# A change to a kernel

A Trainium2 kernel in Tile. Each change is traced through the code before it is run; then its result is given, and at the end why.

## The inputs

From the reference program:

~~~python
D_MODEL = 1024
BATCH = 1
SEQ = 1024
DEPTH = 1
N_META = 16
GRID_W = 64
HEAD_DIM = 64
BLOCK = 128
A_HEADS = 4
B_HEADS = 8
NA_ROWS_MAX = 8
NA_COLS = 16
C_HEADS = 8
C_KV_HEADS = 2
WINDOW = 128
T5_BUCKETS = 32
T5_MAX_DIST = 128
D_FF = 2816
N_BRANCH = 3
BRANCH_W = 512
A_COLS = 3 * A_HEADS * 2 * HEAD_DIM
B_COLS = 3 * B_HEADS * HEAD_DIM
C_COLS = (C_HEADS + 2 * C_KV_HEADS) * HEAD_DIM
IN_COLS = A_COLS + B_COLS + C_COLS
EPS = 1e-6
NEG = -1e30
kernel_name = "hybrid_gated_diff_natten_swa_encoder"
_drawn_inputs = setup_inputs
def setup_inputs(seed: int = 0) -> dict:
    key = jax.random.key(seed)
    ks = jax.random.split(key, 24)
    f32 = jnp.float32
    D = D_MODEL
    def nrm(k, shape, scale):
        return jax.random.normal(k, shape, f32) * scale
    def gain(k, shape):
        return 1.0 + 0.05 * jax.random.normal(k, shape, f32)
    return {
        "x": nrm(ks[0], (BATCH, SEQ, D), 1.0),
        "meta_tokens": nrm(ks[1], (N_META, D), 1.0),
        "t5_table": nrm(ks[2], (T5_BUCKETS, A_HEADS + C_HEADS), 0.5),
        "norm_ffn1": gain(ks[3], (DEPTH, D)),
        "w_ffn1_in": nrm(ks[4], (DEPTH, D, 2 * D_FF), D ** -0.5),
        "w_ffn1_out": nrm(ks[5], (DEPTH, D_FF, D), D_FF ** -0.5),
        "norm_mix": gain(ks[6], (DEPTH, D)),
        "w_in": nrm(ks[7], (DEPTH, D, IN_COLS), D ** -0.5),
        "lambda_q1": nrm(ks[8], (DEPTH, HEAD_DIM), 0.1),
        "lambda_k1": nrm(ks[9], (DEPTH, HEAD_DIM), 0.1),
        "lambda_q2": nrm(ks[10], (DEPTH, HEAD_DIM), 0.1),
        "lambda_k2": nrm(ks[11], (DEPTH, HEAD_DIM), 0.1),
        "subln_gain": gain(ks[12], (DEPTH, 2 * HEAD_DIM)),
        "natten_rpb": nrm(ks[13], (DEPTH, B_HEADS, 2 * NA_ROWS_MAX - 1, 2 * NA_COLS - 1), 0.5),
        "sink_logits": nrm(ks[14], (DEPTH, C_HEADS), 0.5),
        "w_branch": nrm(ks[15], (DEPTH, N_BRANCH, BRANCH_W, D), BRANCH_W ** -0.5),
        "w_gate": nrm(ks[16], (DEPTH, N_BRANCH, D, D), D ** -0.5),
        "w_out": nrm(ks[17], (DEPTH, D, D), D ** -0.5),
        "norm_ffn2": gain(ks[18], (DEPTH, D)),
        "w_ffn2_in": nrm(ks[19], (DEPTH, D, 2 * D_FF), D ** -0.5),
        "w_ffn2_out": nrm(ks[20], (DEPTH, D_FF, D), D_FF ** -0.5),
        "final_norm": gain(ks[21], (D,)),
    }
def setup_inputs(seed=0):
    import zlib
    import numpy as np
    out = dict(_drawn_inputs(seed))
    spreads = {}
    factors = {'lambda_k1': 8.0,
     'lambda_q2': 8.0,
     'subln_gain': 3.041,
     'sink_logits': 72.43,
     'norm_ffn2': 3.164}
    for name, (base, spread) in spreads.items():
        noise = np.random.default_rng([zlib.crc32(name.encode()), seed]).standard_normal(out[name].shape)
        drawn = base * np.exp(spread * noise) if base else spread * noise
        out[name] = __import__('jax').numpy.asarray(drawn.astype(out[name].dtype))
    for name, factor in factors.items():
        out[name] = (out[name] * factor).astype(out[name].dtype)
    return out
~~~

## The kernel

This version passes the check below. Parts that the changes do not touch are left out, as marked.

~~~python
import math
from contextlib import ExitStack
import concourse.bass as bass
import concourse.tile as tile
from concourse import mybir
from concourse.masks import make_identity
from concourse._compat import with_exitstack
F32 = mybir.dt.float32
F32R = mybir.dt.float32r
AF = mybir.ActivationFunctionType
ALU = mybir.AluOpType
P = 128
D = 1024
S = 1024
NM = 16
NT = S + NM
KT = D // P
DFF = 2816
NHT = DFF // P
EPS = 1e-6
BIG = 1e30
REL_A = 2064
REL_C = 512
REL_M = 160
NVEC = REL_A + REL_C + REL_M
WB = 128
W1 = NT // 4
W2 = S // 4
SLOT = (0, 1, 3, 4, 5, 6, 2)
class Trunk:
    def __init__(self, ctx, tc, a):
        self.ctx, self.tc, self.nc, self.a = ctx, tc, tc.nc, a
        self.rr = 0
    def setup(self):
        nc, tc, ctx, a = self.nc, self.tc, self.ctx, self.a
        self.cp = ctx.enter_context(tc.tile_pool(name="cp", bufs=1))
        self.pp = ctx.enter_context(tc.tile_pool(name="pp", bufs=1, space=bass.MemoryType.PSUM))
        self.dr = ctx.enter_context(tc.tile_pool(name="dr", bufs=1, space=bass.MemoryType.DRAM))
        cp = self.cp
        self.ident = cp.tile([P, P], F32, name="ident")
        make_identity(nc, self.ident)
        self.ones = cp.tile([P, P], F32, name="ones")
# ... lines 43 to 52 stand in the diff
        nc.vector.memset(self.zero16, 0.0)
        self.onec = cp.tile([P, NM], F32, name="onec")
        nc.vector.memset(self.onec, 1.0)
        self.R = cp.tile([P, NT], F32, name="R")
        self.gT = cp.tile([P, 25], F32, name="gT")
        self.g08 = cp.tile([P, 1], F32, name="g08")
        self.lamc = cp.tile([P, 2], F32, name="lamc")
        self.nsink = cp.tile([P, 8], F32, name="nsink")
        self.t15 = cp.tile([P, 8], F32, name="t15")
        self.h1d = self.dr.tile([KT, P, S], F32, name="h1d")
        self.h2t = self.dr.tile([8, P, D], F32, name="h2t")
        self.opd = self.dr.tile([3, 2, 7, P, 4 * W1], F32, name="opd")
        self.actd = self.dr.tile([NHT, P, S], F32, name="actd")
        self.optd = self.dr.tile([3, 2, 7, P, 1024], F32, name="optd")
        self.yd = self.dr.tile([12, P, S], F32, name="yd")
        self.gd = self.dr.tile([3 * KT, P, S], F32, name="gd")
        self.vecd = self.dr.tile([12, NVEC], F32, name="vecd")
        self.repA = self.dr.tile([P, 4 * REL_A], F32, name="repA")
        self.repC = self.dr.tile([P, 8 * (REL_C + REL_M)], F32, name="repC")
        self.rpbd = self.dr.tile([120, WB], F32, name="rpbd")
        self.repB = self.dr.tile([64, 120 * WB], F32, name="repB")
    BANKS = {"d": 1, "s": 3, "t": 3, "o": 1}
    DT = "stdstost"
    def ps(self, tag):
        return self.pp.tile([P, 512], F32, tag="ps_" + tag, name="ps_" + tag, bufs=self.BANKS[tag])
    def psd(self):
        tag = self.DT[self.rr % len(self.DT)]
        self.rr += 1
        return self.ps(tag)
    def copy_r(self, out, in_, scale=1.0):
        self.nc.scalar.activation(out, in_, AF.Copy, scale=scale)
# ... lines 84 to 88 left out
    def wcols(self, w, col, sub=None, raw=None):
        nc, wp = self.nc, self.wp
        if raw is None:
            raw = wp.tile([P, D], F32, tag="wr", name="wr", bufs=1)
# ... lines 93 to 96 left out
        H, L = (self.up.tile([P, 512], F32R, tag=tag, name=tag, bufs=4) for tag in ("wH", "wL"))
# ... lines 98 to 101 left out
    def dense(self, ps, W, XH, XL, c0, n, nk=KT):
        mm = self.nc.tensor.matmul
        order = self.KORD if nk == KT else range(nk)
        for i, k in enumerate(order):
            H, L = W[k // 4]
            ks = slice(k % 4 * P, (k % 4 + 1) * P)
            mm(ps[:, :n], H[:, ks], XH[k][:, c0:c0 + n], start=(i == 0), stop=False)
            mm(ps[:, :n], H[:, ks], XL[k][:, c0:c0 + n], start=False, stop=False)
            mm(ps[:, :n], L[:, ks], XH[k][:, c0:c0 + n], start=False, stop=(i == nk - 1))
    pre = {}
    def ahead(self, W, col, chunks, tags):
        for (c0, n), tag in zip(chunks, tags):
            self.pre[col, c0] = ps = self.ps(tag)
            self.dense(ps, W, self.uh, self.ul, c0, n)
    def proj(self, box, col, c0, n):
        ps = self.pre.pop((col, c0), None)
        if ps is None:
            ps = self.dps()
            self.dense(ps, box["W"], self.uh, self.ul, c0, n)
        return ps
    def wfirst(self, col):
        W = self.W0.pop(col, None)
        return self.wcols(self.w_in, col, self.sub_pool) if W is None else W
    def new_u(self):
        self.uh = [self.up.tile([P, NT], F32R, tag=f"uh{k}", name=f"uh{k}") for k in range(KT)]
        self.ul = [self.up.tile([P, NT], F32R, tag=f"ul{k}", name=f"ul{k}") for k in range(KT)]
    def split_u(self, k, h, gcol, c0, n):
        g = self.gT[:, gcol + k:gcol + k + 1]
        self.nc.scalar.activation(self.uh[k][:, c0:c0 + n], h, AF.Copy, scale=g)
# ... lines 131 to 137 stand in the diff
            grp = [blocks[i]]
            while i + len(grp) < len(blocks) and len(grp) < 3 and blocks[i + len(grp)][2] == P and grp[0][2] == P:
                grp.append(blocks[i + len(grp)])
            n = grp[0][2]
            w = n * len(grp)
# ... lines 143 to 160 stand in the diff
        while i < len(blocks):
            b, n = blocks[i][0], blocks[i][2]
            k = 1
            while i + k < len(blocks) and blocks[i + k][2] == n:
                k += 1
            cs = slice(b, b + k)
# ... lines 167 to 175 stand in the diff
        for i, n in enumerate(("norm_ffn1", "norm_mix", "norm_ffn2")):
            nc.scalar.dma_start(out=cs[8 * i:8 * i + 8], in_=a[n][0].rearrange("(k p) -> k p", p=P))
        nc.scalar.dma_start(out=cs[24:25], in_=a["subln_gain"])
        pg = self.psd()
        nc.tensor.transpose(pg[:, :25], cs[:25, :], self.ident[:25, :25])
        nc.vector.tensor_copy(self.gT, pg[:, :25])
        nc.vector.tensor_scalar_mul(self.g08, pg[:, 24:25], 1.0 - 0.2)
    def load_x(self, pool, hT, blocks):
        nc, a = self.nc, self.a
        for b, c0, n in blocks:
            p1, th, tl = self.slot_tags(pool, 1, 6 if b == 8 else b % 7)
            xt = p1.tile([P, D], F32, tag=tl, name="xt")
            src = a["meta_tokens"] if b == 8 else a["x"][0, b * P:(b + 1) * P, :]
            nc.sync.dma_start(out=xt[:n], in_=src)
            for kq in range(2):
                ps = self.psd()
                for k in range(4):
                    nc.tensor.transpose(ps[:, k * n:(k + 1) * n], xt[:n, (4 * kq + k) * P:(4 * kq + k + 1) * P],
                                        self.ident[:n, :n])
                src = ps[:, :4 * n].rearrange("p (k c) -> p k c", c=n)
                dst = hT[:, 4 * kq:4 * kq + 4, c0:c0 + n]
                if kq or 4 <= b < 8:
                    nc.scalar.copy(dst, src)
                else:
                    nc.vector.tensor_copy(dst, src)
            sq = p1.tile([P, D], F32, tag=th, name="sq0")
            st = pool.tile([P, 2], F32, tag="st", name="st", bufs=4)
            nc.scalar.activation(sq[:n], xt[:n], AF.Square, accum_out=st[:n, 0:1])
            nc.vector.tensor_scalar(out=st[:n, 0:1], in0=st[:n, 0:1], scalar1=1.0 / D, scalar2=EPS,
                                    op0=ALU.mult, op1=ALU.add)
            nc.gpsimd.tensor_tensor(out=st[:n, 1:2], in0=st[:n, 0:1], in1=self.mhalf[:n, 0:1], op=ALU.pow)
            self.rstd_rows(st, [(1, c0, n)], pool)
    BW = 384
    def bias_steps(self, pool):
        nc, a = self.nc, self.a
        def lam():
            lt = pool.tile([P, 4, 64], F32, tag="lt", name="lt")
            for i, n in enumerate(("lambda_q1", "lambda_k1", "lambda_q2", "lambda_k2")):
                nc.gpsimd.dma_start(out=lt[:, i, :], in_=a[n].broadcast_to([P, 64]))
            ls = pool.tile([P, 2], F32, tag="st", name="ls", bufs=4)
            for i in range(2):
                nc.vector.tensor_tensor_reduce(out=lt[:, 2 * i, :], in0=lt[:, 2 * i, :], in1=lt[:, 2 * i + 1, :],
                                               scale=1.0, scalar=0.0, op0=ALU.mult, op1=ALU.add,
                                               accum_out=ls[:, i:i + 1])
            le = pool.tile([P, 2], F32, tag="st", name="le", bufs=4)
            nc.scalar.activation(le, ls, AF.Exp)
# ... lines 222 to 252 left out
        def rpb():
            rt = pool.tile([120, WB], F32, tag="lt", name="rt")
            nc.vector.memset(rt, 0.0)
            nc.gpsimd.dma_start(out=rt[:, 48:79], in_=a["natten_rpb"][0].rearrange("h r c -> (h r) c"))
            nc.vector.tensor_scalar_mul(rt, rt, -1.0)
            nc.gpsimd.dma_start(out=self.rpbd, in_=rt)
# ... lines 259 to 262 left out
    def skew(self, rep, rows, row_w, off, dims):
        src = rep[0:1, 0:1]
        return bass.AP(tensor=src.tensor, offset=src.offset + off, ap=[[row_w - 1, rows]] + [list(d) for d in dims])
    def slot_tags(self, pool, b, i):
        z = self.zmap(b, i)
        if z is None:
# ... lines 269 to 280 left out
    def build_b(self, pool, bt, w, blk, h, gcol, c0, tags):
# ... lines 282 to 289 left out
        for q, t in ((0, b11), (1, b12), (3, b22), (2, b21)):
            hs = slice((q % 2) * w, (q % 2) * w + w)
            rs = slice(c0 + hs.start, c0 + hs.stop)
            for kk in range(4):
                k = kk + 4 * (q // 2)
                nc.vector.scalar_tensor_tensor(
                    out=t[:, kk * w:(kk + 1) * w], in0=h[:, k, hs], scalar=self.gT[:, gcol + k:gcol + k + 1],
                    in1=self.R[:, rs], op0=ALU.mult, op1=ALU.mult)
# ... lines 298 to 301 left out
        t2, t3, t4 = b11, b12, b21
        tt(out=t1, in0=b12, in1=b11, op=ALU.subtract)
        tt(out=t2, in0=b22, in1=t1, op=ALU.subtract)
        tt(out=t3, in0=b22, in1=b12, op=ALU.subtract)
        tt(out=t4, in0=t2, in1=b21, op=ALU.subtract)
        for i, src in ((2, t2), (3, t3), (4, t1), (6, b22), (5, t4)):
# ... lines 308 to 320 left out
    def station(self, pool, srcs, nk=4):
        nc = self.nc
        n = nk * P
        ra = self.up.tile([P, D], F32, tag="wr", name="ra")
        rb = pool.tile([P, D], F32, tag="wr2", name="rb")
        a11, a12, a21, a22 = raw = [r[:, o:o + n] for r in (ra, rb) for o in (0, 512)]
        for t, src in zip(raw, srcs):
            nc.sync.dma_start(out=t.rearrange("p (k c) -> p k c", c=P), in_=src)
        s1 = pool.tile([P, 512], F32, tag="s1", name="s1")[:, :n]
        s2 = pool.tile([P, 512], F32, tag="s2", name="s2")[:, :n]
        tt = nc.gpsimd.tensor_tensor
        def mats(i):
            if i == 0:
                tt(out=s1, in0=a21, in1=a22, op=ALU.add)
                tt(out=s2, in0=s1, in1=a11, op=ALU.subtract)
                tt(out=a21, in0=a11, in1=a21, op=ALU.subtract)
            src = (a11, a12, s2, a21, s1, a22, s2)[i]
            W = self.wsplit(src)
            if i == 2:
                tt(out=s2, in0=a12, in1=s2, op=ALU.subtract)
            return W
        return mats
    def products(self, mats, bts, w, nk, evac, after=None):
        mm = self.nc.tensor.matmul
        for i in range(7):
            H, L = mats(i)
            for b, bt in bts:
# ... lines 348 to 350 left out
                ps = self.psd()[:, :w]
                for x, (ks, (bH, bL), cs) in enumerate(sl):
                    mm(ps, H[:, ks], bH[:, cs], start=(x == 0), stop=False)
                    mm(ps, H[:, ks], bL[:, cs], start=False, stop=False)
                for x, (ks, (bH, bL), cs) in enumerate(sl):
                    mm(ps, L[:, ks], bH[:, cs], start=False, stop=(x == nk - 1))
                evac(b, i, ps)
            if after is not None:
                after(i)
    def vadd(self, out, a, b, op=ALU.add):
        self.nc.vector.tensor_tensor(out=out, in0=a, in1=b, op=op)
    def ffn_in(self, pool, w_in, bt, w, second, emit, after):
        nc = self.nc
        units = [(0, (0,)), (1, (0,)), (0, (1,)), (1, (1,))] + [(j, (0, 1)) for j in range(2, NHT)]
        for x, (j, blks) in enumerate(units):
# ... lines 366 to 395 left out
    def ffn_out(self, bt, w, srcs, build, groups, scratch, cview, done):
        nks = (4, 4, 3)
        for c, nk in enumerate(nks):
# ... lines 399 to 435 left out
    def ffn1(self, hT):
# ... lines 437 to 439 left out
        with tc.tile_pool(name="f1", bufs=1, reuse_waits="tile") as pool:
# ... lines 441 to 443 left out
            self.load_x(pool, hT, [(8, 0, NM)] + [(b, NM + P * b, P) for b in range(4)])
            self.build_b(pool, bt, w, 0, hT[:, :, 0:2 * w], 0, 0, ("oA0", "oT0", "e0"))
            acts = {}
            nxt = [[None] * 7, [None] * 7]
            def second():
                self.load_x(pool, hT, [(b, NM + P * b, P) for b in range(4, 8)])
                self.build_b(pool, bt, w, 1, hT[:, :, 2 * w:4 * w], 0, 2 * w, ("oA1", "oT1", "e1"))
            side = self.bias_steps(pool)
            def emit(j, b, g, u):
# ... lines 453 to 458 left out
                nc.vector.scalar_tensor_tensor(out=o[:, q:q + 2, :].rearrange("p i w -> p (i w)"), in0=g, scalar=0.5,
                                               in1=u, op0=ALU.mult, op1=ALU.mult)
                if j % 2 == 0:
                    return
                t = pool.tile([P, 4, w], F32, tag=f"oT{b}", name="tsum")
                self.tsums([t[:, i, :] for i in range(4)], *(o[:, i, :] for i in range(4)))
                c, kk = j // 8, (j // 2) % 4
                dst = self.opd[c, b][:, :, kk * w:(kk + 1) * w].rearrange("s p w -> p s w")
                nc.sync.dma_start(out=dst[:, 0, :], in_=o[:, 0, :])
                nc.sync.dma_start(out=dst[:, 1:3, :], in_=o[:, 2:4, :])
                nc.sync.dma_start(out=dst[:, 3:7, :], in_=t)
            def build(c, b, i, nk):
                return self.load_b(pool, b, i, w, self.opd[c, b, SLOT[i], :, :nk * w], nk)
            def after(i):
                for b in range(2):
                    nxt[b][i] = build(0, b, i, 4)
            self.ffn_in(pool, a["w_ffn1_in"][0], bt, w, second, emit, after)
            def srcs(c, n, nk):
                rows = w1o[8 * c * P:(8 * c + 2 * nk) * P, :].rearrange("(k i p) d -> i p k d", i=2, p=P)
                return [rows[i, :, :, m * P:(m + 1) * P] for m in (n, n + 4) for i in range(2)]
            ssum = pool.tile([P, NT], F32, tag="oA1", name="ssum")
            def square(m):
                if m == 0:
                    nc.scalar.activation(ssum, hT[:, m, :], AF.Square)
                    return
                sq = pool.tile([P, NT], F32, tag=f"oT{m // 4}", name="sq")
                nc.scalar.activation(sq, hT[:, m, :], AF.Square)
                (nc.vector if m % 4 == 3 else nc.gpsimd).tensor_add(ssum, ssum, sq)
            def done(n, b, i):
                if i == 6 and b and n < 3:
                    for m in (n, n + 4):
# ... lines 490 to 495 stand in the diff
            wv, wk = [self.wcols(self.w_in, c) for c in (1024, 512)]
            self.W0 = {1024: wv, 512: wk}
# ... lines 498 to 514 stand in the diff
    QCH = [(NM, 512), (NM + 512, 512)]
    VCH = [(0, 272), (272, 256), (528, 256), (784, 256)]
    def q_steps(self, col, box):
        nc, mp = self.nc, self.mp
        def step(i, c0, n):
            def f():
                if i == 0:
                    box["W"] = self.wcols(self.w_in, col, self.sub_pool)
                    box["q"] = mp.tile([P, 2, S], F32R, tag="q", name="q", bufs=2)
                T = box["q"]
                ps = self.proj(box, col, c0, n)
                t = mp.tile([P, 512], F32, tag="t", name="t", bufs=2)
                nc.vector.scalar_tensor_tensor(out=t, in0=ps, scalar=-0.125, in1=self.R[:, c0:c0 + n],
                                               op0=ALU.mult, op1=ALU.mult)
                cs = slice(c0 - NM, c0 - NM + n)
                self.copy_r(T[0:64, 0, cs], t[0:64])
                self.copy_r(T[64:128, 1, cs], t[64:128])
                self.sub(T[64:128, 0, cs], t[0:64], T[0:64, 0, cs].bitcast(F32))
                self.sub(T[0:64, 1, cs], t[64:128], T[64:128, 1, cs].bitcast(F32))
            return f
        return [step(i, c0, n) for i, (c0, n) in enumerate(self.QCH)]
    def k_steps(self, col, box, kind):
        nc, mp = self.nc, self.mp
        width = 1136 if kind == "C" else NT
        def step(i, c0, n):
            def f():
                if i == 0:
                    box["W"] = self.wfirst(col)
# ... lines 543 to 550 left out
                nc.vector.tensor_mul(t[:, :n], ps[:, :n], self.R[:, c0:c0 + n])
                if kind == "A":
                    pieces = [(t[:, :n], lambda z: z[:, c0:c0 + n])]
                elif kind == "B":
                    if i == 0:
                        pieces = [(t[:, 0:16], lambda z: z[:, 512:528]), (t[:, 16:272], lambda z: z[:, 0:256])]
                    else:
                        d0 = c0 - NM if i == 1 else c0
                        pieces = [(t[:, :n], lambda z: z[:, d0:d0 + n])]
                else:
                    off = 16 if i == 0 else 0
                    pieces = []
                    for b in (2 * i, 2 * i + 1):
                        pieces.append((t[:, off:off + P], lambda z, b=b: z[:, 144 * b:144 * b + P]))
                        off += P
                    if i == 0:
                        pieces.append((t[:, None, 0:16].broadcast_to([P, 7, 16]),
# ... lines 568 to 582 left out
        return [step(i, c0, n) for i, (c0, n) in enumerate(self.VCH)]
    def v_steps(self, col, box, kind):
        nc, mp = self.nc, self.mp
# ... lines 586 to 600 left out
        def step(i, c0, n):
            def f():
                if i == 0:
                    box["W"] = self.wfirst(col)
                    box["v"] = mp.tile([P, 9, 2 * P], F32R, tag="v", name="v", bufs=2)
                    if kind == "B":
                        box["vs"] = mp.tile([P, 4, 2 * P], F32R, tag="vs", name="vs", bufs=2)
                        box["mv"] = mp.tile([P, NM], F32, tag="mv", name="mv", bufs=1)
# ... lines 609 to 612 left out
                if kind == "B" and i >= 2:
                    nc.vector.tensor_mul(t[:, :n], ps[:, :n], self.R[:, c0:c0 + n])
                    tv = t[:, 256:416].rearrange("p (b c) -> p b c", c=80)
                    nc.vector.tensor_copy(tv[:, :, 0:64], t[:, :256].rearrange("p (b c) -> p b c", c=P)[:, :, 0:64])
                    nc.vector.tensor_copy(tv[:, :, 64:80], box["mv"][:, None, :].broadcast_to([P, 2, NM]))
# ... lines 618 to 625 left out
                nc.vector.tensor_mul(t[:, :n], ps[:, :n], self.R[:, c0:c0 + n])
                if kind == "B" and i == 0:
                    nc.vector.tensor_copy(box["mv"], t[:, 0:NM])
# ... lines 629 to 632 left out
                if i == 0:
                    pm = self.ps("t")
                    nc.tensor.transpose(pm[:NM, 0:P], t[:, 0:NM], self.ident)
                    split(v, pm, slice(8, 9), slice(0, NM), 1)
            return f
        return [step(i, c0, n) for i, (c0, n) in enumerate(self.VCH)]
    def gate_steps(self, br, n, box):
        nc, mp = self.nc, self.mp
        def step(i, c0, w):
            def f():
# ... lines 643 to 647 left out
                nc.vector.tensor_mul(t, ps, self.R[:, c0:c0 + w])
                nc.sync.dma_start(out=self.gd[br * KT + n, :, c0 - NM:c0 - NM + w], in_=t)
            return f
        return [step(i, c0, w) for i, (c0, w) in enumerate(self.QCH)]
    def scores(self, ps, q, s, qs, kh, kl, ks, n, koff=0):
# ... lines 653 to 656 left out
    def ttr(self, out, ps, bias, init, acc):
        self.nc.vector.tensor_tensor_reduce(out=out, in0=ps, in1=bias, scale=1.0, scalar=init, op0=ALU.add,
                                            op1=ALU.min, accum_out=acc)
    def cells(self, lst, rows, n):
        nc, mp = self.nc, self.mp
        pt = self.ps("t")
        for i, src in enumerate(lst):
            nc.tensor.transpose(pt[:rows, i * P:(i + 1) * P], src, self.ident)
# ... lines 665 to 667 left out
        self.copy_r(pH[:rows, :w], pt[:rows, :w])
        self.sub(pL[:rows, :w], pt[:rows, :w], pH[:rows, :w].bitcast(F32))
# ... lines 670 to 676 left out
    def unit_a(self, h):
        nc, mp = self.nc, self.mp
# ... lines 679 to 690 left out
        def smax(g, qi):
            def f():
# ... lines 693 to 697 left out
                for s in range(2):
                    e = mp.tile([P, NT], F32, tag="s", name="s", bufs=5)
                    for ci, (c0, n) in enumerate(((0, 348), (348, 348), (696, 344))):
# ... lines 701 to 703 left out
                        m = 3 * s + ci
                        self.ttr(e[:, c0:c0 + n], ps[:, :n], st["tb"][:, o:o + n],
                                 3e38 if ci == 0 else mx[:, m - 1:m], mx[:, m:m + 1])
                    nc.scalar.activation(e, e, AF.Exp, bias=mx[:, 3 * s + 2:3 * s + 3], scale=-1.0,
                                         accum_out=z[:, s:s + 1])
                    E.append(e)
# ... lines 710 to 713 left out
                nc.vector.scalar_tensor_tensor(out=E[0], in0=E[0], scalar=c[:, 0:1], in1=E[1],
                                               op0=ALU.mult, op1=ALU.add)
                st[qi] = E[0]
            return f
        def av(g, b):
            def f():
                v = bv["v"]
                if b == -1:
                    st["o"] = self.ps("o")
                    lst = [st[qi][:, 0:NM] for qi in range(2)]
                    rows = NM
                else:
                    lst = [st[qi][:, NM + (b + t) * P:NM + (b + t + 1) * P] for t in range(2) for qi in range(2)]
                    rows = P
                pH, pL = self.cells(lst, rows, len(lst))
                o = st["o"]
                def acc():
                    for t in range(len(lst) // 2):
                        kt = 8 if b == -1 else b + t
                        cs = slice(256 * t, 256 * t + 256)
                        first, last = b == -1, b == 6 and t == 1
                        mm = nc.tensor.matmul
                        mm(o[:, :256], v[:rows, kt, 0:P], pH[:rows, cs], start=first, stop=False)
                        mm(o[:, :256], v[:rows, kt, 0:P], pL[:rows, cs], start=False, stop=False)
                        mm(o[:, :256], v[:rows, kt, P:2 * P], pH[:rows, cs], start=False, stop=last)
                self.defer(acc)
            return f
        def norm(g):
            def f():
                self.defer(None)
                o = st["o"]
                sq = mp.tile([P, 256], F32, tag="sq", name="sq", bufs=2)
                nc.scalar.activation(sq, o[:, :256], AF.Square)
# ... lines 747 to 760 stand in the diff
            return f
        for g in range(4):
            if g % 2 == 0:
                steps.append(table(4 if g == 0 else 0))
            steps += [smax(g, 0), smax(g, 1)]
            steps += [av(g, b) for b in (-1, 0, 2, 4, 6)]
            steps.append(norm(g))
        return proj, steps
    def unit_b(self, t):
        nc, mp = self.nc, self.mp
        bq, bk, bv = {}, {}, {}
        proj = (self.v_steps(2560 + t * P, bv, "B") + self.k_steps(2048 + t * P, bk, "B")
                + self.q_steps(1536 + t * P, bq))
        steps = []
        st = {}
        def pos(b):
            return P * b + (NM if b >= 4 else 0)
        def table(s):
            def f():
                h = 2 * t + s
                tb = mp.tile([P, 1600], F32, tag="tb", name="tb", bufs=2)
                f3 = tb[:, :1024].rearrange("p (r y) -> p r y", y=64)
                base = h * 15 * WB + 63
                nc.sync.dma_start(out=f3[0:64, 0:15, :], in_=self.skew(
                    self.repB, 64, 120 * WB, base, [[WB, 15], [1, 64]]))
                nc.sync.dma_start(out=f3[64:128, 1:16, :], in_=self.skew(
                    self.repB, 64, 120 * WB, base, [[WB, 15], [1, 64]]))
                nc.gpsimd.memset(f3[0:64, 15:16, :], BIG)
                nc.gpsimd.memset(f3[64:128, 0:1, :], BIG)
                nc.gpsimd.tensor_tensor(out=f3, in0=f3, in1=self.cmask[:, None, :].broadcast_to([P, 16, 64]),
                                        op=ALU.add)
# ... lines 792 to 796 left out
        def smax(s, rp):
            def f():
                q, kh, kl = bq["q"], bk["kh"], bk["kl"]
                tb = st["tb"]
                if 2 <= rp <= 5:
                    sb = rp - 2
                    p0, nl = pos(sb), 512 - P * sb
                    segs = [(0, nl, 0, tb[:, 1024:1024 + nl]), (nl, NM, 576, self.zero16),
                            (nl + NM, 576 - nl, nl, tb[:, 1024 + nl:1600])]
                    width, cut = 592, (256, 384, 256, 336)[sb]
                elif rp < 2:
                    L = 7 - 2 * rp
                    p0, width, cut = 0, 528, 264
                    segs = [(0, 512, 0, tb[:, L * 64:L * 64 + 512]), (512, NM, 512, self.zero16)]
                else:
                    L = 15 - 2 * rp
                    p0, width, cut = 512, 528, 264
                    segs = [(0, NM, 512, self.zero16), (NM, 512, 0, tb[:, L * 64:L * 64 + 512])]
# ... lines 815 to 818 left out
                for b0, b1 in ((0, cut), (cut, width)):
                    ps = self.ps("s")
                    self.scores(ps, q, s, slice(rp * P, (rp + 1) * P), kh[:, s, :], kl, p0 + b0, b1 - b0)
                    for so, sn, dst, bias in segs:
                        lo, hi = max(so, b0), min(so + sn, b1)
                        if lo >= hi:
                            continue
                        self.ttr(e[:, dst + lo - so:dst + hi - so], ps[:, lo - b0:hi - b0],
                                 bias[:, lo - so:hi - so], 3e38 if np_ == 0 else mx[:, np_ - 1:np_],
                                 mx[:, np_:np_ + 1])
                        np_ += 1
                nc.scalar.activation(e[:, :width], e[:, :width], AF.Exp, bias=mx[:, np_ - 1:np_], scale=-1.0,
# ... lines 831 to 835 left out
        def av(s, g, part):
            def f():
# ... lines 838 to 848 left out
                if g in (0, 3):
# ... lines 850 to 858 left out
                    else:
                        pH, pL = self.cells([e[:, 512:528] for e in (e0, e1)], NM, 2)
                        acc(v[:NM, 8, vc], pH[:NM, :256], pL[:NM, :256], None, full, False, True)
# ... lines 862 to 880 left out
        def fin(s, g):
            def f():
                o = st["o"]
                r, x = slice(64 * s, 64 * s + 64), slice(64 - 64 * s, 128 - 64 * s)
                tmp = mp.tile([P, 256], F32, tag="sq", name="tmp", bufs=2)
# ... lines 886 to 890 left out
        for s in range(2):
            steps.append(table(s))
            for g in range(4):
                steps += [smax(s, 2 * g), smax(s, 2 * g + 1)]
                steps += [av(s, g, part) for part in range(3)]
                steps.append(fin(s, g))
        return proj, steps
    def unit_c(self, t, shared):
        nc, mp = self.nc, self.mp
# ... lines 900 to 909 left out
        def table():
            tb0 = mp.tile([P, 1600], F32, tag="tb", name="tb", bufs=2)
            tb = tb0[:, :1376].rearrange("p (h c) -> p h c", c=688)
            for i in range(2):
                h = 2 * t + i
                b = h * w
                for d0, n, off in ((0, P, b + 128), (144, P, b + 256), (288, P, b + 384),
                                   (416, P, b + 256), (544, NM, b + REL_C + 144), (560, P, b + 384)):
                    nc.sync.dma_start(out=tb[:, i, d0:d0 + n], in_=self.skew(self.repC, P, 8 * w, off, [[1, n]]))
                nc.gpsimd.tensor_scalar_mul(tb[:, i, P:P + NM], self.onec, self.t15[:, h:h + 1])
                nc.gpsimd.memset(tb[:, i, 272:288], BIG)
            st["tb"] = tb
        def smax(j):
            def f():
# ... lines 924 to 930 left out
                for i in range(2):
# ... lines 932 to 935 left out
                    nc.scalar.activation(e[:, i, :n], e[:, i, :n], AF.Exp, bias=mx[:, i:i + 1], scale=-1.0,
# ... lines 937 to 939 left out
                nc.scalar.activation(mx[:, 4:6], mx[:, 2:4], AF.Exp)
# ... lines 941 to 946 left out
        def av(j):
            def f():
# ... lines 949 to 952 left out
                blocks = [(b, 144 * (b - max(j - 1, 0))) for b in range(max(j - 1, 0), min(j + 1, 7) + 1)]
                groups = [blocks[0:2], blocks[2:3]] if len(blocks) == 3 else [blocks]
                first = True
                for grp in groups:
                    pH, pL = self.cells([e[:, i, c:c + P] for _, c in grp for i in range(2)], P, 0)
                    for x, (b, _) in enumerate(grp):
                        cs = slice(256 * x, 256 * x + 256)
                        mm(o[:, :256], v[:, b, vc], pH[:, cs], start=first, stop=False)
                        mm(o[:, :256], v[:, b, vc], pL[:, cs], start=False, stop=False)
                        first = False
                pH, pL = self.cells([e[:, i, P:P + NM] for i in range(2)], NM, 0)
                mm(o[:, :256], v[:NM, 8, vc], pH[:NM, :256], start=False, stop=False)
                mm(o[:, :256], v[:NM, 8, vc], pL[:NM, :256], start=False, stop=True)
                tmp = mp.tile([P, 256], F32, tag="sq", name="tmp", bufs=2)
                nc.scalar.copy(tmp[0:64], o[64:128, :256])
                if j % 2 == 0:
                    st["y"] = mp.tile([P, 256], F32, tag="y", name="y", bufs=2)
                y = st["y"]
                ys = slice(P * (j % 2), P * (j % 2) + P)
                nc.vector.tensor_add(y[0:64, ys], o[0:64, 0:128], tmp[0:64, 0:128])
                nc.vector.tensor_add(y[64:128, ys], o[0:64, 128:256], tmp[0:64, 128:256])
                if j % 2:
                    nc.sync.dma_start(out=self.yd[8 + t, :, P * (j - 1):P * (j + 1)], in_=y)
            return f
        steps.append(table)
        for j in range(8):
            steps += [smax(j), av(j)]
        return proj, steps
    def mixer(self):
        nc, a, tc = self.nc, self.a, self.tc
        with tc.tile_pool(name="mp", bufs=1, reuse_waits="tile") as mp:
# ... lines 984 to 990 stand in the diff
            self.dps = self.psd
            for f in units[0][0]:
                f()
            self.dps = lambda: self.ps("d")
            gates = [self.gate_steps(i // KT, i % KT, {}) for i in range(3 * KT)]
            gi = 0
            for i, (_, steps) in enumerate(units):
                fill = list(units[i + 1][0]) if i + 1 < len(units) else []
                for _ in range(self.GATES[i]):
                    fill += gates[gi]
                    gi += 1
                if i + 1 == len(units):
                    fill += [self.branch1_load] + self.branch0_steps()
                done = 0
                for k, f in enumerate(steps):
                    f()
                    want = (k + 1) * len(fill) // len(steps)
                    while done < want:
                        fill[done]()
                        done += 1
            self.W1 = self.wbranch(1, 0)
            self.merge()
    def load_y(self, i, H, L):
        raw = L[:, :S].bitcast(F32)
        self.nc.sync.dma_start(out=raw, in_=self.yd[i])
        self.copy_r(H[:, :S], raw)
        self.sub(L[:, :S], raw, H[:, :S].bitcast(F32))
    def wbranch(self, br, n):
        nc = self.nc
        raw = self.wp.tile([P, 512], F32, tag="wr", name="wr", bufs=1)
# ... lines 1021 to 1023 left out
    def branch0_steps(self):
        up = self.up
        box = {}
        self.mg = []
        def step(n, ci):
            def f():
                if n == 0 and ci == 0:
# ... lines 1031 to 1034 left out
                if ci == 0:
                    box["W"] = self.wbranch(0, n)
                    if n < 7:
                        self.mg.append(up.tile([P, S], F32, tag=f"ul{n}", name=f"mg{n}"))
                    else:
                        self.mg.append(self.mp.tile([P, S], F32, tag="s", name=f"mg{n}", bufs=5))
                ps = self.ps("dt"[ci])
                self.dense(ps, box["W"], box["H"], box["L"], 512 * ci, 512, nk=4)
                self.nc.scalar.copy(self.mg[n][:, 512 * ci:512 * ci + 512], ps)
            return f
        return [step(n, ci) for n in range(KT) for ci in range(2)]
    def branch1_load(self):
        mp = self.mp
# ... lines 1048 to 1056 left out
        mp = self.mp
# ... lines 1058 to 1065 left out
    def merge(self):
        nc, tc, mp = self.nc, self.tc, self.mp
        mg = self.mg
        tc.keep_in_program_order(nc.scalar.preload_act_table_set("sigmoid_and_others"))
# ... lines 1070 to 1074 left out
        for br in (1, 2):
            yH, yL = self.y1 if br == 1 else self.branch2_load()
            for n in range(KT):
# ... lines 1078 to 1081 left out
                W = self.W1 if br == 1 and n == 0 else self.wbranch(br, n)
                for ci in range(2):
                    cs = slice(512 * ci, 512 * ci + 512)
                    pb = self.psd()
                    self.dense(pb, W, yH, yL, 512 * ci, 512, nk=4)
# ... lines 1087 to 1090 left out
        for n in range(KT):
            self.ul.append(self.up.tile([P, NT], F32R, tag=f"ul{(n + 7) % 8}", name=f"ul{n}"))
        cols = [(n, 0, S) for n in range(6)] + [(n, 512 * ci, 512) for ci in range(2) for n in range(6, KT)]
        for n, c0, w in cols:
            cs = slice(c0, c0 + w)
            self.copy_r(self.uh[n][:, cs], mg[n][:, cs])
            self.sub(self.ul[n][:, cs], mg[n][:, cs], self.uh[n][:, cs].bitcast(F32))
    def out_proj(self, pool, hp, hT):
        nc, a = self.nc, self.a
        mh, ml = self.uh, self.ul
        ssum = None
        for ci in range(2):
            cs = slice(512 * ci, 512 * ci + 512)
            prev, ssum = ssum, (hp if ci else pool).tile([P, 512], F32, tag="ssum" if ci else "bh06", name="ssum")
            for n in range(KT):
                W = self.wcols(a["w_out"][0], n * P, raw=pool.tile([P, D], F32, tag="wr2", name="rb") if n % 2 else None)
                res = pool.tile([P, 512], F32, tag=("oA1", "e1")[n % 2], name="res")
                nc.sync.dma_start(out=res, in_=self.h1d[n][:, cs])
                ps = self.psd()
                self.dense(ps, W, mh, ml, 512 * ci, 512)
                nc.vector.tensor_add(hT[:, n, cs], ps, res)
                if n == 0:
                    nc.scalar.activation(ssum, hT[:, n, cs], AF.Square)
                else:
                    sq = pool.tile([P, 512], F32, tag="oT1", name="sq")
                    nc.scalar.activation(sq, hT[:, n, cs], AF.Square)
                    nc.vector.tensor_add(ssum, ssum, sq)
                if ci and n == 0:
                    self.token_half(pool, hT, prev, 0)
# ... lines 1120 to 1126 stand in the diff
        pt = self.ps("t")
        for i in range(4):
            nc.tensor.transpose(pt[:, i * P:(i + 1) * P], hT[:, n, (4 * ci + i) * P:(4 * ci + i + 1) * P], self.ident)
        nc.scalar.copy(tt, pt.rearrange("p (i c) -> p i c", c=P))
        nc.scalar.dma_start(out=self.h2t[4 * ci:4 * ci + 4, :, n * P:(n + 1) * P].rearrange("i p c -> p i c"), in_=tt)
    def ffn2(self, hp):
        nc, a, tc = self.nc, self.a, self.tc
        w = W2
        w2o = a["w_ffn2_out"][0]
        with tc.tile_pool(name="f2", bufs=1, reuse_waits="tile") as pool:
            hT = hp.tile([P, KT, S], F32, tag="h", name="h2T")
            ssum = self.out_proj(pool, hp, hT)
            bt = [[None] * 7, [None] * 7]
            self.zmap = lambda b, i: i if b else 7 if i == 4 else None
            self.build_b(pool, bt, w, 0, hT[:, :, 0:512], 16, NM, ("oA0", "oT0", "e0"))
            nxt = [[None] * 7, [None] * 7]
            def second():
                self.token_half(pool, hT, ssum, 1)
                self.build_b(pool, bt, w, 1, hT[:, :, 512:1024], 16, NM + 512, ("oA1", "oT1", "e1"))
            acts, wos = {}, {}
            side = [(n, ci) for ci in range(2) for n in range(KT)]
            def emit(j, b, g, u):
                if j > 2 and b == 0 and side:
                    self.token_major(pool, hT, *side.pop(0), "oA1")
                o = acts[b] = pool.tile([P, 512], F32, tag="oA0", name="act")
                nc.vector.scalar_tensor_tensor(out=o, in0=g, scalar=0.5, in1=u, op0=ALU.mult, op1=ALU.mult)
                nc.sync.dma_start(out=self.actd[j, :, 512 * b:512 * b + 512], in_=o)
                jj = 2 * (j // 2)
                if j % 2 == 0:
                    wos[b] = pool.tile([P, 4, w], F32, tag=("oT0", "oT1")[b], name="wo")
# ... lines 1157 to 1175 left out
            hacc = hp.tile([P, 8, D], F32, tag="h", name="hacc")
            for i in range(8):
                nc.sync.dma_start(out=hacc[:, i, :], in_=self.h2t[i])
            fn = pool.tile([P, D], F32, tag="oA0", name="fn")
            nc.gpsimd.dma_start(out=fn, in_=a["final_norm"].rearrange("(o d) -> o d", o=1).broadcast_to([P, D]))
            def srcs(c, n, nk):
                rows = self.actd[8 * c:8 * c + 2 * nk].rearrange("(k i) p t -> i p k t", i=2)
                return [rows[i, :, :, m * P:(m + 1) * P] for m in (n, n + 4) for i in range(2)]
            fst = {}
            def done(n, b, i):
# ... lines 1186 to 1189 left out
                first = i in (1, 4)
                if first:
                    fst[m] = pool.tile([P, 4], F32, tag="fst", name="fst", bufs=4)
                st = fst[m]
                sq = pool.tile([P, 512], F32, tag="oT1", name="fsq")
                nc.scalar.activation(sq, hacc[:, m, 512 * q:512 * q + 512], AF.Square, accum_out=st[:, q:q + 1])
                if first:
                    return
                nc.vector.tensor_add(st[:, 2:3], st[:, 0:1], st[:, 1:2])
                nc.vector.tensor_scalar(out=st[:, 2:3], in0=st[:, 2:3], scalar1=1.0 / D, scalar2=EPS,
                                        op0=ALU.mult, op1=ALU.add)
                nc.gpsimd.tensor_tensor(out=st[:, 3:4], in0=st[:, 2:3], in1=self.mhalf[:, 0:1], op=ALU.pow)
                for hh in range(2):
                    cs = slice(512 * hh, 512 * hh + 512)
                    h = hacc[:, m, cs]
                    nc.vector.scalar_tensor_tensor(out=h, in0=h, scalar=st[:, 3:4], in1=fn[:, cs],
                                                   op0=ALU.mult, op1=ALU.mult)
                    nc.sync.dma_start(out=a["out"][0, m * P:(m + 1) * P, cs], in_=h)
            self.pool = pool
            self.ffn_out(nxt, 512, srcs, build, lambda bt: [(0, bt)],
                         lambda b: [pool.tile([P, 512], F32, tag=t, name="ev") for t in ("e0", "e1", "oT0")],
                         lambda n, r, b, q: hacc[:, n + 4 * r, 512 * q:512 * q + 512], done)
    def run(self):
# ... lines 1213 to 1215 left out
        self.up = self.wp = self.ctx.enter_context(tc.tile_pool(name="up", bufs=1, reuse_waits="tile"))
        with tc.tile_pool(name="h1", bufs=1, side="right", reuse_waits="tile") as hp:
            self.ffn1(hp.tile([P, KT, NT], F32, tag="h", name="hT"))
        self.mixer()
        hp = self.ctx.enter_context(tc.tile_pool(name="h2", bufs=1, side="right", reuse_waits="tile"))
# ... lines 1221 to 1250 left out
def kernel(**inputs):
# ... lines 1252 to 1265 left out
    for i, (shape, dtype) in enumerate(_OUTS):
# ... lines 1267 to 1272 left out
~~~

## The check

Each version is built for the chip and then run in the instruction-level simulator with its race detector on. The run must end, and the outputs must be finite and agree with the reference within bounds. A version can fail by a data race, a semaphore race, a deadlock, NaN or inf, wrong values, a read of memory that it has not written, or a refusal by the build. The simulator fills memory that was never written with NaN and refuses most reads of bytes that still belong to an earlier tile. Tile gives a tile its slot at its first write; tiles of one tag take their slots in the order in which the code first writes them, while other ready work may be reordered; a deadlock over slots is found when the kernel is built.

## Change 1, to the kernel above

~~~diff
--- before.py
+++ after.py
@@ -43,10 +43,10 @@
         nc.vector.memset(self.ones, 1.0)
         self.o1024 = cp.tile([P, 2], F32, name="o1024")
         nc.vector.memset(self.o1024, 1.0 / D)
-        self.epsc = cp.tile([P, 1], F32, name="epsc")
-        nc.vector.memset(self.epsc, EPS)
-        self.epsp = cp.tile([P, 1], F32, name="epsp")
-        nc.vector.memset(self.epsp, EPS * P)
+        self.eps = cp.tile([P, 3], F32, name="eps")
+        for i, n in enumerate((1, P, D)):
+            nc.vector.memset(self.eps[:, i:i + 1], EPS * n)
+        self.epsc = {n: self.eps[:, i:i + 1] for i, n in enumerate((1, P, D))}
         self.mhalf = cp.tile([P, 16], F32, name="mhalf")
         nc.vector.memset(self.mhalf, -0.5)
         self.zero16 = cp.tile([P, NM], F32, name="zero16")
@@ -131,7 +131,7 @@
         self.nc.vector.scalar_tensor_tensor(
             out=self.ul[k][:, c0:c0 + n], in0=h, scalar=g, in1=self.uh[k][:, c0:c0 + n].bitcast(F32),
             op0=ALU.mult, op1=ALU.subtract)
-    def rstd_rows(self, r, blocks, pool, tag=None):
+    def rstd_rows(self, r, blocks, pool):
         nc = self.nc
         i = 0
         while i < len(blocks):
@@ -143,18 +143,17 @@
             dg = pool.tile([P, w], F32, tag="dg" if w <= P else "lt", name="dg", bufs=2 if w <= P else 1)
             for q, (b, c0, _) in enumerate(grp):
                 nc.vector.tensor_scalar_mul(dg[:n, q * n:(q + 1) * n], self.ident[:n, :n], r[:n, b:b + 1])
-            ps = self.ps(tag) if tag else self.psd()
+            ps = self.psd()
             nc.tensor.matmul(ps[:, :w], self.ones[:n, :], dg[:n, :w], start=True, stop=True)
             c0 = grp[0][1]
             nc.scalar.copy(self.R[:, c0:c0 + w], ps[:, :w])
             i += len(grp)
-    def stats_from_rows(self, rows, pool, blocks, base, tag=None, between=None):
+    def stats_from_rows(self, ssum, pool, blocks, base):
         nc = self.nc
-        ps = self.ps(tag) if tag else self.psd()
+        ps = self.psd()
         for b, c0, n in blocks:
-            for i, t in enumerate(rows):
-                nc.tensor.matmul(ps[:n, 2 * b:2 * b + 2], t[:, c0 - base:c0 - base + n], self.o1024,
-                                 start=(i == 0), stop=(i == len(rows) - 1))
+            nc.tensor.matmul(ps[:n, 2 * b:2 * b + 2], ssum[:, c0 - base:c0 - base + n], self.o1024,
+                             start=True, stop=True)
         v = pool.tile([P, 16], F32, tag="stv", name="stv")
         r = pool.tile([P, 16], F32, tag="str", name="str")
         i = 0
@@ -167,9 +166,15 @@
             nc.vector.tensor_scalar_add(v[:n, cs], ps[:n, 2 * b:2 * b + 2 * k:2], EPS)
             nc.gpsimd.tensor_tensor(out=r[:n, cs], in0=v[:n, cs], in1=self.mhalf[:n, 0:k], op=ALU.pow)
             i += k
-        if between is not None:
-            between()
-        self.rstd_rows(r, blocks, pool, tag)
+        self.rstd_rows(r, blocks, pool)
+    def rsqrt(self, r, t, ps, n):
+        nc = self.nc
+        nc.scalar.activation(r, ps, AF.Ln, bias=self.epsc[1], scale=1.0 / n)
+        nc.scalar.activation(r, r, AF.Exp, scale=-0.5)
+        nc.scalar.activation(t, r, AF.Square)
+        nc.vector.scalar_tensor_tensor(out=t, in0=ps, scalar=self.epsc[n], in1=t, op0=ALU.add, op1=ALU.mult)
+        nc.vector.tensor_scalar(out=t, in0=t, scalar1=-0.5 / n, scalar2=1.5, op0=ALU.mult, op1=ALU.add)
+        nc.vector.tensor_mul(r, r, t)
     def load_gains(self, pool):
         nc, a = self.nc, self.a
         cs = pool.tile([32, P], F32, tag="dg", name="cs", bufs=2)
@@ -490,6 +495,7 @@
                         nc.sync.dma_start(out=self.h1d[m], in_=hT[:, m, NM:NT])
                         square(m)
             self.pool = pool
+            tc.keep_in_program_order(nc.scalar.preload_act_table_set("natural_log_exp_and_others"))
             self.ffn_out(nxt, w, srcs, build, lambda bt: [(b, [bt[b]]) for b in range(2)],
                          lambda b: pool.tile([P, 3, w], F32, tag=f"e{b}", name="ev").rearrange("p q w -> q p w"),
                          lambda n, r, b, q: hT[:, n + 4 * r, (2 * b + q) * w:(2 * b + q + 1) * w], done)
@@ -498,17 +504,24 @@
             self.new_u()
             for k in self.KORD[:6]:
                 self.split_u(k, hT[:, k, :], 8, 0, NT)
-            last = []
-            for k, tag in ((3, "oT0"), (7, "oT1")):
+            chunks = [(0, 272), (272, 512), (784, 256)]
+            sums = [(self.ps("t"), c0, n) for c0, n in chunks]
+            def add_up(t, first, last):
+                for ps, c0, n in sums:
+                    nc.tensor.matmul(ps[:, :n], self.ones, t[:, c0:c0 + n], start=first, stop=last)
+            add_up(ssum, True, False)
+            for k, tag in ((7, "oT1"), (3, "oT0")):
                 for c0, n in ((0, 272), (272, NT - 272)):
                     self.split_u(k, hT[:, k, c0:c0 + n], 8, c0, n)
                     if c0 == 0:
                         sq = pool.tile([P, NT], F32, tag=tag, name="sq")
                         nc.scalar.activation(sq, hT[:, k, :], AF.Square)
-                        last.append(sq)
-            self.ahead(wv, 1024, self.VCH[:1], "sss")
-            self.stats_from_rows([ssum] + last, pool, [(b, NM + P * b, P) for b in range(8)] + [(8, 0, NM)], 0, "t",
-                                 lambda: self.ahead(wv, 1024, self.VCH[1:], "so" if 1 == 2 else "sso"))
+                if k == 3:
+                    self.ahead(wv, 1024, self.VCH[:1], "sss")
+                add_up(sq, False, k == 3)
+            for (ps, c0, n), tag in zip(sums, ("s1", "s2", "s1")):
+                self.rsqrt(self.R[:, c0:c0 + n], pool.tile([P, 512], F32, tag=tag, name="rt")[:, :n], ps[:, :n], D)
+            self.ahead(wv, 1024, self.VCH[1:], "ssso"[1:])
             self.ahead(wk, 512, self.VCH[:1], "d")
             for k in (3, 7):
                 nc.sync.dma_start(out=self.h1d[k], in_=hT[:, k, NM:NT])
@@ -747,14 +760,7 @@
                 pm = self.ps("t")
                 nc.tensor.matmul(pm[:, :256], self.ones, sq, start=True, stop=True)
                 r = mp.tile([P, 256], F32, tag="y", name="rs", bufs=2)
-                nc.scalar.activation(r, pm[:, :256], AF.Ln, bias=self.epsc, scale=1.0 / P)
-                nc.scalar.activation(r, r, AF.Exp, scale=-0.5)
-                t2 = mp.tile([P, 256], F32, tag="sq", name="t2", bufs=2)
-                nc.scalar.activation(t2, r, AF.Square)
-                nc.vector.scalar_tensor_tensor(out=t2, in0=pm[:, :256], scalar=self.epsp, in1=t2,
-                                               op0=ALU.add, op1=ALU.mult)
-                nc.vector.tensor_scalar(out=t2, in0=t2, scalar1=-0.5 / P, scalar2=1.5, op0=ALU.mult, op1=ALU.add)
-                nc.vector.tensor_mul(r, r, t2)
+                self.rsqrt(r, mp.tile([P, 256], F32, tag="sq", name="t2", bufs=2), pm[:, :256], P)
                 nc.vector.scalar_tensor_tensor(out=r, in0=o[:, :256], scalar=self.g08, in1=r,
                                                op0=ALU.mult, op1=ALU.mult)
                 nc.sync.dma_start(out=self.yd[h, :, 256 * g:256 * g + 256], in_=r)
@@ -984,7 +990,6 @@
             self.mp = mp
             self.cmask = mp.tile([P, 64], F32, tag="cm", name="cmask")
             nc.sync.dma_start(out=self.cmask, in_=a["colmask"])
-            tc.keep_in_program_order(nc.scalar.preload_act_table_set("natural_log_exp_and_others"))
             shared = ({}, {})
             units = [self.unit_a(h) for h in range(4)] + [self.unit_b(t) for t in range(4)] + \
                     [self.unit_c(t, shared) for t in range(4)]
@@ -1120,7 +1125,7 @@
         return ssum
     def token_half(self, pool, hT, ssum, ci):
         nc = self.nc
-        self.stats_from_rows([ssum], pool, [(b, NM + 512 * ci + P * b, P) for b in range(4)], NM + 512 * ci)
+        self.stats_from_rows(ssum, pool, [(b, NM + 512 * ci + P * b, P) for b in range(4)], NM + 512 * ci)
     def token_major(self, pool, hT, n, ci, tag):
         nc = self.nc
         tt = pool.tile([P, 4, P], F32, tag=tag, name="tt")
~~~

### Trace

1. Hunks in order.
- setup: `epsc`, `epsp` become one `eps` [P,3] tile holding EPS·1, EPS·128, EPS·1024; `self.epsc` is a dict keyed 1, P, D.
- `rstd_rows`: `tag` dropped, PSUM from `psd()`.
- `stats_from_rows`: one `ssum`, one matmul per block; `tag` and `between` dropped.
- new `rsqrt(r, t, ps, n)`.
- ffn1: the Ln/Exp table preload moves ahead of `ffn_out`.
- ffn1 tail: three `ps_t` tiles accumulate `ones.T @` squares; `rsqrt` writes `R` through scratch tags `s1`, `s2`; `ahead` calls move.
- `norm` in `unit_a`: inline code replaced by `rsqrt`.
- mixer: preload removed.
- `token_half`: passes `ssum` bare.

2. `eps`. Three memsets write columns 0, 1, 2 with EPS·1, EPS·P, EPS·D. The dict maps 1, 128, 1024 to the same columns through the same `enumerate`. Keys used: 1, `P`, `D`; all present. Each slice is a [P,1] fp32 operand at byte offset 0, 4 or 8, aligned to its element. The old uses of `epsc` and `epsp` in `norm` are both removed; other uses would lie in left-out lines.

3. `rstd_rows`, `stats_from_rows`. The printed callers are `load_x` (`self.rstd_rows(st, [(1, c0, n)], pool)`, no tag) and `token_half` (before: one row, no tag, no `between`). With one row the old flags were `start=(0==0)`, `stop=(0==0)`, equal to the new True, True. Four groups share a bank at columns 2b:2b+2; each is complete in one matmul, and the Trainium skill, "PSUM — Partial Sum Buffer", states that a first matmul clears bits and leaves data, so earlier columns survive.

4. Does `psd()` rotation shift? The removed call used tag `"t"`, hence `self.ps(tag)`, which leaves `self.rr` alone. The new code uses `self.ps("t")`. `rr` is unchanged at the mixer.

5. `rsqrt` algebra. With S = ps: r0 = exp(−0.5·ln(S/n + EPS)); t = (S + EPS·n)·r0²; t = 1.5 − 0.5·t/n; r = r0·t. This is one Newton step for (S/n+EPS)^−0.5. For n = P it matches the removed lines term by term. `r`, `t` and `ps` have equal widths at both calls. The `scalar_tensor_tensor` takes one PSUM tensor, `in1` and the scalar from SBUF at partition 0: legal for VectorE. No GpSimd instruction touches PSUM.

6. `norm`: the `t2` tile is now created before the Ln, but its first write is still the Square after the Exp. Tag `sq` (bufs=2) is first written in the order `sq`, `t2` as before; `sq` is freed by the matmul, on which the Ln already depends.

7. Chunks. (0,272), (272,512), (784,256) cover 0..272, 272..784, 784..1040 = NT. Each width is at most 512 fp32, one bank. `ones` is [128,128] fp32 and `t[:, c0:c0+n]` fp32, so `ps[m, c]` = Σp t[p, c] on all 128 partitions, the broadcast form that `R` holds. Scale is 1/D with `ones`, where the old code used `o1024`; both give the mean over 1024.

8. Are all eight squares counted? `done` squares m in (n, n+4) for n < 3: 0, 4, 1, 5, 2, 6 into `ssum`; m = 0 comes first and writes all NT columns. The loop adds k = 7 then k = 3, `sq` covering all of `hT[:, k, :]`. `add_up(sq, ...)` sits at the level of the `for k` body and sees the `sq` made at c0 = 0. Flags per bank: start on `ssum`, neither on k = 7, stop on k = 3. Eight tiles, once each.

9. Can another start clear an open group? The three sums are three live `ps_t` tiles, and `BANKS["t"]` = 3, one bank each. Between the k = 7 and k = 3 accumulation comes `ahead(wv, 1024, VCH[:1], "sss")`: zip gives one chunk (0,272) on tag `s`, another bank. Its `start=(i == 0)` clears only that bank.

10. Does `ahead` read written data? It reads `uh[k]`, `ul[k]` columns 0:272 for all k. `KORD[:6]` is split before; k = 7 and k = 3 are both split before the `if k == 3` line. The trailing stores `for k in (3, 7)` and the old loop show that these are the two left over from `KORD[:6]`.

11. Slots of `ps_t`: all three are held until `rsqrt` ends. Who asks for a fourth in between? `ahead` uses `s`, then `"ssso"[1:]` = `"sso"`, the same value as the old conditional, then `d`. Held at the end: s 3 of 3, o 1, d 1, as before. Earlier `t` tiles of `ffn_out` are freed by evacuations that precede this code. The next `t` request is in `v_steps` of the mixer, after `rsqrt`, which needs `add_up`, ScalarE, VectorE, the scratch and the `eps` columns. No cycle forms.

12. Scratch `s1`, `s2`, `s1` in pool `f1`, bufs 1. `station` makes these tags [P,512] F32 in the pool it is handed; ffn1 sets `self.pool = pool`; the call of `station` is left out. The new shape is [P,512], so no growth if the pool is `f1`. The third tile waits for the first, whose last reader is `tensor_mul(r, r, t)` of chunk 0, earlier in the code. Each tile is written by the Square on `[:, :n]` before any read, and only `[:, :n]` is read. Earlier `s1`, `s2` tiles have readers inside `ffn_in` and `ffn_out` only.

13. Tags `oT1`, `oT0`: k = 7 takes `oT1`, k = 3 takes `oT0`, the same pairing as before, order swapped. Their earlier holders, the `square` tiles, are freed by adds into `ssum`. `ssum` on `oA1` is read three times by `add_up` and then freed.

14. `R`. Earlier values from `load_x` are read by `build_b` only, long before. The three `rsqrt` calls rewrite 0..1040 fully; Tile orders the in-place ScalarE writes, the VectorE multiply and the mixer's reads through the tile's access history. The PSUM tile is read by ScalarE (Ln) then VectorE, chained through `r` and `t`, so the two never overlap on one bank.

15. The moved preload. It now precedes `ffn_out` of ffn1, whose printed ScalarE functions are Copy and Square; the gate activation belongs to `ffn_in`, written earlier. The Trainium skill, "ScalarE: Activation LUTs", states that this set holds both exp and ln, that cheap functions such as copy fill every set, and that a compiler pass puts a load before any activation that needs one. The new Ln and Exp follow the preload in program order. ScalarE lines inside `ffn_out` are left out.

16. Precision: the old path used `pow`; the new one is Ln, Exp and a Newton step, which squares the table error. The fp32 sum over 1024 terms is regrouped, not shortened.

17. Weighing. No printed line gives a race, an unwritten read, a slot cycle or an illegal operand. The riskiest new access is the three open accumulation groups on `ps_t` with a `dense` in their midst; `self.ps("t")` with `BANKS["t"]` = 3 and the `s` tag of `ahead` close it. A remaining doubt is the pool of `s1`, `s2`, in left-out lines. The forecast is a pass.

Verdict before the run: it passes the check (chance of passing: 85 in 100).

### Result

The version passed the check.

## Why change 1 passed

A near version deadlocked:

~~~text
DeadlockException: Deadlock detected!
Tile epsp_76 (needed by I-77, InstMemset from kernel.py::51) is waiting for a slot of tag 'epsp' (without tag= or offset=, a tile's tag is its name) of pool 'cp' (bufs=1); all of that tag's slots are held by epsp_74.
Tile rt_9360 (needed by I-9363, InstActivation from kernel.py::176) is waiting for a slot of tag 's1' of pool 'f1' (bufs=1); all of that tag's slots are held by rt_9346.
Tile ps_s_9492 (needed by I-9493, InstMatmult from kernel.py::110) is waiting for a slot of tag 'ps_s' (without tag= or offset=, a tile's tag is its name) of pool 'pp' (bufs=3); all of that tag's slots are held by ps_s_9293, ps_s_9318, ps_s_9367.
[cut]
~~~

From that version to this one:

~~~diff
--- before.py
+++ after.py
@@ -44,10 +44,8 @@
         self.o1024 = cp.tile([P, 2], F32, name="o1024")
         nc.vector.memset(self.o1024, 1.0 / D)
-        self.epsc = cp.tile([P, 1], F32, name="epsc")
-        nc.vector.memset(self.epsc, EPS)
-        self.epsp = {}
-        for n in (P, D):
-            self.epsp[n] = cp.tile([P, 1], F32, name="epsp")
-            nc.vector.memset(self.epsp[n], EPS * n)
+        self.eps = cp.tile([P, 3], F32, name="eps")
+        for i, n in enumerate((1, P, D)):
+            nc.vector.memset(self.eps[:, i:i + 1], EPS * n)
+        self.epsc = {n: self.eps[:, i:i + 1] for i, n in enumerate((1, P, D))}
         self.mhalf = cp.tile([P, 16], F32, name="mhalf")
         nc.vector.memset(self.mhalf, -0.5)
@@ -172,8 +170,8 @@
     def rsqrt(self, r, t, ps, n):
         nc = self.nc
-        nc.scalar.activation(r, ps, AF.Ln, bias=self.epsc, scale=1.0 / n)
+        nc.scalar.activation(r, ps, AF.Ln, bias=self.epsc[1], scale=1.0 / n)
         nc.scalar.activation(r, r, AF.Exp, scale=-0.5)
         nc.scalar.activation(t, r, AF.Square)
-        nc.vector.scalar_tensor_tensor(out=t, in0=ps, scalar=self.epsp[n], in1=t, op0=ALU.add, op1=ALU.mult)
+        nc.vector.scalar_tensor_tensor(out=t, in0=ps, scalar=self.epsc[n], in1=t, op0=ALU.add, op1=ALU.mult)
         nc.vector.tensor_scalar(out=t, in0=t, scalar1=-0.5 / n, scalar2=1.5, op0=ALU.mult, op1=ALU.add)
         nc.vector.tensor_mul(r, r, t)
@@ -520,9 +518,9 @@
                         nc.scalar.activation(sq, hT[:, k, :], AF.Square)
                 if k == 3:
-                    self.ahead(wv, 1024, self.VCH[:2], "sss")
+                    self.ahead(wv, 1024, self.VCH[:1], "sss")
                 add_up(sq, False, k == 3)
             for (ps, c0, n), tag in zip(sums, ("s1", "s2", "s1")):
                 self.rsqrt(self.R[:, c0:c0 + n], pool.tile([P, 512], F32, tag=tag, name="rt")[:, :n], ps[:, :n], D)
-            self.ahead(wv, 1024, self.VCH[2:], "ssso"[2:])
+            self.ahead(wv, 1024, self.VCH[1:], "ssso"[1:])
             self.ahead(wk, 512, self.VCH[:1], "d")
             for k in (3, 7):
~~~

The weak place is the set of epsilon constants. `rsqrt` needs EPS·D at the end of `ffn1` and EPS·P later in `norm` of `unit_a`, and the near version writes EPS·P first, so there both must be live together in pool `cp`, which the code opens with `bufs=1`. The message states the deciding rule: without `tag=` or `offset=`, a tile's tag is its name.

The near version ran `cp.tile([P, 1], F32, name="epsp")` for n in (P, D): two tiles, one tag, one slot. `epsp_74`, the one for P, which the loop writes first, holds the slot until its readers in `norm` finish. Those depend on projections scaled by `R`, and `R` is written by `rsqrt(..., D)`, which reads the second tile. Its memset, I-77 on `epsp_76`, waits for that slot, which closes the cycle.

The other two waits likely follow from it. `rt_9360` waits on `s1` because `rt_9346` is stuck at the `scalar_tensor_tensor` that reads `epsp[D]`. `ps_s_9492` waits because the three held tiles have readers that need `R`. Such a deadlock is found at build and yields no program.

This version keeps all three values as columns of one tile, `self.eps = cp.tile([P, 3], F32, name="eps")`, so one slot suffices. The diff also moves one chunk of `ahead` behind `rsqrt`; both versions hold three `ps_s` tiles and one `ps_o` tile, so that move does not touch the cycle. The original kernel was protected by distinct names, `epsc` and `epsp`. Behaviour on a chip: not run.

The trace in hindsight. Steps 7 to 12 carried the forecast: chunks ending at 1040, eight squares, three `ps_t` banks, three `ps_s` tiles held. Step 2 checked the columns and keys of `eps` but never asked about its slot, the point on which the near version deadlocked; step 17 named the accumulation groups as riskiest instead.

Resting on left-out lines, among others: step 2 (other uses of `epsc` and `epsp`), step 10 (`KORD`), step 11 (the next `t` request), step 12 (earlier readers of `s1`, `s2`) and step 15 (ScalarE work in `ffn_out`). The message shows tag `s1` of the `rt` tiles in pool `f1` with bufs=1; it does not name the pool handed to `station`, so the doubt of steps 12 and 17 still rests on left-out lines. The pass settles step 16's precision for the check's inputs.

To carry over. When a change adds a constant tile to a `bufs=1` pool, above all inside a loop, check that tiles which must be live together differ in tag (without `tag=` or `offset=`, a tile's tag is its name), are columns of one tile, or have enough slots by a `bufs=` on the tile. If two share a tag, test whether the first tile's last reader depends on a reader of the second.
